# A change to a kernel

A Trainium2 kernel in raw Bass. Each change is traced through the code before it is run; then its result is given, and at the end why.

## The inputs

From the reference program:

~~~python
D_MODEL = 1024
BATCH = 1
SEQ = 512
DEPTH = 2
N_MIXERS = 2
HEAD_DIM = 128
N_MAIN_HEADS = 12
N_MEM_HEADS = 4
N_MEM = 256
INNER = (N_MAIN_HEADS + N_MEM_HEADS) * HEAD_DIM
MAIN_W = N_MAIN_HEADS * HEAD_DIM
MEM_W = N_MEM_HEADS * HEAD_DIM
RET_KEY_DIM = HEAD_DIM // 2
BLOCK_Q = 128
RET_CHUNK = 128
ROPE_BASE = 10000.0
EPS = 1e-6
NEG = -1e30
FOX_IN = 3 * MAIN_W + N_MAIN_HEADS + MEM_W + INNER
RET_IN = 2 * N_MAIN_HEADS * RET_KEY_DIM + MAIN_W + MEM_W + INNER
N_FOX = len(range(0, DEPTH, N_MIXERS))
N_RET = len(range(1, DEPTH, N_MIXERS))
DEPTH_2 = 1
DILATED_PATTERNS = ((128, 1), (512, 4), (2048, 16))
N_GROUPS = len(DILATED_PATTERNS)
HEADS_PER_GROUP = 4
N_HEADS_A = N_GROUPS * HEADS_PER_GROUP
QKV_WIDTH = N_HEADS_A * HEAD_DIM
ATTN_OUT = HEADS_PER_GROUP * HEAD_DIM
CONV_DIM = D_MODEL
CONV_WIDTH = 31
D_FF = 2816
FFN_CONV_WIDTH = 3
N_BUCKETS = 32
MAX_DISTANCE = 2048
IN_WIDTH = 3 * QKV_WIDTH + 2 * CONV_DIM + 2 * D_MODEL
RMS_EPS = 1e-6
LN_EPS = 1e-5
def setup_inputs(seed=0):
    out = dict(first_inputs(seed))
    for name, value in second_inputs(seed + 1).items():
        if name != "x":
            out[name + "_2"] = value
    return out
def setup_inputs(seed=0):
    import zlib
    import numpy as np
    out = dict(_drawn_inputs(seed))
    spreads = {}
    factors = {'mem_norm_g': 8.0, 'b_gate_2': 8.0, 'conv_ln_b_2': 3.381, 'ffn_conv_b_2': 3.38}
    for name, (base, spread) in spreads.items():
        noise = np.random.default_rng([zlib.crc32(name.encode()), seed]).standard_normal(out[name].shape)
        drawn = base * np.exp(spread * noise) if base else spread * noise
        out[name] = __import__('jax').numpy.asarray(drawn.astype(out[name].dtype))
    for name, factor in factors.items():
        out[name] = (out[name] * factor).astype(out[name].dtype)
    return out
~~~

## The kernel

This version passes the check below. Parts that the changes do not touch are left out, as marked.

~~~python
from contextlib import ExitStack
from typing import NamedTuple
import concourse.bass as bass
import numpy as np
from concourse import mybir
F32 = mybir.dt.float32
F32R = mybir.dt.float32r
BF16 = mybir.dt.bfloat16
ALU = mybir.AluOpType
ACT = mybir.ActivationFunctionType
AX = mybir.AxisListType.X
P = 128
S = 512
D = 1024
KC = D // P
NT = S // P
NMEM = 256
MT = NMEM // P
HEADS = 12
# ... lines 20 to 25 left out
DK = P // 2
EPS = 1e-6
LN_EPS = 1e-5
NEG = -1e30
SCALE = float(P) ** -0.5
# ... lines 31 to 33 left out
FFC = 3
D_FF = 2816
FC = D_FF // P
HOT = (384, 256, 256)
HOT_AT, HOT_ALL = (0, 384, 640), 896
# ... lines 39 to 41 left out
BUCKETS = 32
# ... lines 43 to 46 left out
RING = 4
HI_AHEAD, LO_AHEAD = 3, 2
class Phase(NamedTuple):
# ... lines 50 to 57 left out
    def slot(self, par, b):
        return self.place(par, b) % RING
    def g(self, i, k):
        return i * self.ng + (self.G + k)
    def bank(self, k):
        return (self.G + k) % 2
def phases():
    out, B, G = {}, 0, 0
    for name, turns, nb, ng in (
        ("forget", 1, 1, 1), ("fox", HEADS, 4, 4), ("mem0", MEM_HEADS, 4, 4), ("wo0", KC // 2, 4, 2),
        ("ret", HEADS // 2, 6, 6), ("mem1", MEM_HEADS, 4, 4), ("wo1", KC // 2, 4, 2),
        ("glu", KC, 2, 2), ("dil", 1, 9 * JOINED, 9 * JOINED), ("mix", KC, 4, 4),
        ("out", KC // 2, 2, 2), ("up", FC, 2, 2), ("down", KC // 2, 6, 2)):
        out[name] = Phase(B, G, nb, ng)
# ... lines 72 to 77 stand in the diff
V_FINALPRE, V_HALFGATE, V_COLS = 104, 112, 128
def build(nc, t, out):
    PH, TOTAL = phases()
    order = list(PH)
    ctx = ExitStack()
    with ctx:
        def sb(name, shape, dt=F32, scope=ctx):
            return scope.enter_context(nc.sbuf_tensor(name, shape, dt))
        def pb(name):
            return ctx.enter_context(nc.psum_tensor(name, [P, 512], F32))
        def sem(name):
            return ctx.enter_context(nc.semaphore(name))
        X = sb("X", [P, KC, S])
        Hh = sb("Hh", [P, KC, S], F32R)
        Hl = sb("Hl", [P, KC, S], F32R)
        whi = [sb(f"whi{s}", [P, KC, P], F32R) for s in range(RING)]
        with ExitStack() as landing:
            wraw = [sb(f"wraw{s}", [P, KC, P], F32, landing) for s in range(RING)]
        wlo = [sb(f"wlo{s}", [P, KC, P], F32R) for s in range(RING)]
        ident = sb("ident", [P, P])
        mean_d = sb("mean_d", [P, P])
        vec = sb("vec", [P, V_COLS])
        dwT = sb("dwT", [P, KC * CONV + 8])
        ffT = sb("ffT", [P, 4 * 2 * FC])
        rms = sb("rms", [P, S])
        acc = sb("acc", [P, S])
        sq = sb("sq", [P, S])
        sq2 = sb("sq2", [P, S])
        small = sb("small", [P, 208])
# ... lines 107 to 120 stand in the diff
        with ExitStack() as one:
            Oh = sb("Oh", [P, INNER // P, S], F32R, one)
            Ol = sb("Ol", [P, INNER // P, S], F32R, one)
            Mh = sb("Mh", [P, KC, NMEM], F32R, one)
            Ml = sb("Ml", [P, KC, NMEM], F32R, one)
            q = sb("q", [P, S], F32, one)
            k = sb("k", [P, S], F32, one)
            vT = sb("vT", [P, S], F32, one)
# ... lines 129 to 136 left out
            rcos = sb("rcos", [P, S], F32, one)
            rsin = sb("rsin", [P, S], F32, one)
        f_x, f_a, f_b, f_one = probs[0:HEADS, 0:S], probs[0:HEADS, S:2 * S], probsT[0:HEADS, 0:S], probsT[0:HEADS, S:2 * S]
        cbias, cdiag = decay[0], decay[1]
        osq, decayed = (sq2, ob[1]), (probsT, probs)
        maskf, acc2 = sq2[:, 0:P], z[0]
# ... lines 143 to 179 left out
            gelu = sb("gelu", [P, S], F32, three)
        proj = [pb(f"proj{i}") for i in range(2)]
        A = [pb(f"A{i}") for i in range(4)]
        PV = pb("PV")
# ... lines 184 to 189 stand in the diff
        by_layout = lambda x: x.rearrange("p (a b c) -> p a b c", a=2, b=2)
        d_stats = dstat[:, 0:32].rearrange("p (a b k c) -> p a b k c", a=2, b=2, k=2)
        d_m, d_l = d_stats[:, :, :, 0, :], d_stats[:, :, :, 1, :]
# ... lines 193 to 196 left out
        c_dram = nc.dram_tensor("c_scratch", (HEADS, S), F32, kind="Internal").ap()
        b_dram = nc.dram_tensor("bias_scratch", (HEADS, HOT_ALL), F32, kind="Internal").ap()
# ... lines 199 to 205 left out
        w_landed = [sem(f"w_landed{s}") for s in range(RING)]
        w_hi = sem("w_hi")
        w_lo = sem("w_lo")
        w_used = sem("w_used")
        evac = sem("evac")
        in_x, in_mem, in_vec, in_const = sem("in_x"), sem("in_mem"), sem("in_vec"), sem("in_const")
        in_rope, in_bucket, in_c, in_btab = sem("in_rope"), sem("in_bucket"), sem("in_c"), sem("in_btab")
        in_decay = [sem(f"in_decay{e}") for e in range(2)]
        act_turn, sp_turn, dve_turn = sem("act_turn"), sem("sp_turn"), sem("dve_turn")
        c_stored, b_stored, c_masked = sem("c_stored"), sem("b_stored"), sem("c_masked")
        dve_own, act_own = sem("dve_own"), sem("act_own")
        rb_set = sem("rb_set")
        turned0 = sem("turned0")
        taken0 = sem("taken0")
        mem_sq, mem_rms, mem_scaled, mem_turned, mem_hi, mem_lo = (sem(x) for x in ("mem_sq", "mem_rms", "mem_scaled", "mem_turned", "mem_hi", "mem_lo"))
        b_made, b_out, o_last = sem("b_made"), sem("b_out"), sem("o_last")
        h_hi, h_ready = sem("h_hi"), sem("h_ready")
        sq_ready, sq2_ready, acc_done = sem("sq_ready"), sem("sq2_ready"), sem("acc_done")
        stats, rms_ready, sq2_scaled = sem("stats"), sem("rms_ready"), sem("sq2_scaled")
        f_step, f_act, c_ready = sem("f_step"), sem("f_act"), sem("c_ready")
        scores, maxed, exped, normed = sem("scores"), sem("maxed"), sem("exped"), sem("normed")
        turned, probs_out, pv_done, o_done = sem("turned"), sem("probs_out"), sem("pv_done"), sem("o_done")
        v_turned, v_out, z_tanh, gated = sem("v_turned"), sem("v_out"), sem("z_tanh"), sem("gated")
        r_scores, r_decayed, r_pv, r_ob, r_ms, r_rms, r_out = (sem(x) for x in ("r_scores", "r_decayed", "r_pv", "r_ob", "r_ms", "r_rms", "r_out"))
        r_half = sem("r_half")
        r_vturned, r_v, r_swap, r_roped, r_tanh, r_table = (sem(x) for x in ("r_vturned", "r_v", "r_swap", "r_roped", "r_tanh", "r_table"))
        g_tanh, g_in, g_conv = sem("g_tanh"), sem("g_in"), sem("g_conv")
        l_mean, l_centred, l_sq, l_var, l_rms, l_normed, l_tanh, l_gated, l_hi, l_lo = (sem(x) for x in (
            "l_mean", "l_centred", "l_sq", "l_var", "l_rms", "l_normed", "l_tanh", "l_gated", "l_hi", "l_lo"))
        d_scores, d_maxed, d_normed, d_turned, d_out, d_pv = (sem(x) for x in ("d_scores", "d_maxed", "d_normed", "d_turned", "d_out", "d_pv"))
        d_exped, d_stored, d_came, d_diff, d_weights, d_factor = (sem(x) for x in ("d_exped", "d_stored", "d_came", "d_diff", "d_weights", "d_factor"))
        d_vturned, d_v, d_hi, d_lo = sem("d_vturned"), sem("d_v"), sem("d_hi"), sem("d_lo")
# ... lines 238 to 244 stand in the diff
            if not isinstance(value, int) or value > 0:
                eng.wait_ge(s, value)
        def apart(eng, counter):
            eng.sem_inc(counter, 1)
        class Own:
            def __init__(self, eng, s):
                self.eng, self.s, self.base, self.k = eng, s, 0, 0
            def mark(self, ins):
                ins.then_inc(self.s, 1)
                self.k += 1
            def settle(self):
                self.eng.wait_ge(self.s, self.base + self.k)
# ... lines 257 to 313 left out
        PART = ((0, 4 * P), (4 * P, 3 * P), (7 * P, 4 * P), (11 * P, 4 * P))
        SCORE_AT = (((0, 0), (0, P), (1, 0), (1, 2 * P)), ((0, 0), (0, 2 * P), (1, 0), (1, 2 * P)))
# ... lines 316 to 319 left out
        def ret_place(e, j):
            bank, at = ((A[e], 0), (A[2 + e], 0), (PV, 2 * P * e), (A[2 + e], 3 * P))[j]
# ... lines 322 to 325 left out
        def _(sp):
            def load(name, i, b, par=0):
                ph = PH[name]
                n, s = ph.n(i, b), ph.slot(par, b)
                w, col, row, rows = source(name, i, b)
                since(sp, w_used, n - (RING - 1))
# ... lines 332 to 348 stand in the diff
                    continue
                pars = pairs(name)
                with sp.Fori(0, TURNS[name] // pars) as h:
                    for par in range(pars):
                        for b in range(PH[name].nb):
                            load(name, h * pars + par, b, par)
            for x in (0, 1, 2, 3, 4, 6, 5, 7):
                h, i = divmod(x, NT)
                if x in (4, 5):
                    sp.wait_ge(o_dve, x - 3)
                else:
                    sp.wait_ge(o_act, x + 1 if x < 4 else x - 1)
                sp.dma_start(out[0, i * P:(i + 1) * P, h * S:(h + 1) * S],
                             otile[:, i, h * S:(h + 1) * S]).then_inc(stored, 16)
            sp.wait_ge(stored, 16 * 2 * NT)
        @block.gpsimd
        def _(pool):
            def split(name, i, b, par=0):
                ph = PH[name]
                n, s = ph.n(i, b) + LO_AHEAD, (ph.place(par, b) + LO_AHEAD) % RING
                if isinstance(n, int) and n >= TOTAL:
                    return
# ... lines 371 to 398 stand in the diff
                    row = c_dram[0:1, :]
                else:
                    pool.wait_ge(maxed, i)
                    row = c_dram[bass.ds(i, 1), :]
                pool.dma_start(cbias[:], row.broadcast_to([P, S])).then_inc(in_c, 16)
# ... lines 404 to 409 stand in the diff
                for e in range(2):
                    since(pool, r_decayed, 2 * i + (e - 1))
                    src = t["c_decay"][2 * i + e] if isinstance(i, int) else t["c_decay"][bass.ds(2 * i + e, 1)].rearrange("a p n -> (a p) n")
                    pool.dma_start(decay[e][:], src).then_inc(in_decay[e], 16)
                for b in range(6):
                    split("ret", i, b, par)
# ... lines 416 to 434 left out
            pool.wait_ge(b_stored, 16)
            pool.wait_ge(rms_ready, 4)
# ... lines 437 to 446 left out
        def _(act):
            own = Own(act, act_own)
            f = act.activation
            def split(name, i, b, par=0):
                ph = PH[name]
                n, n0 = ph.n(i, b) + HI_AHEAD, ph.place(par, b) + HI_AHEAD
                if isinstance(n, int) and n >= TOTAL:
                    return
                s = n0 % RING
                act.wait_ge(w_landed[s], landed(ph, i, n0, par))
                r = rows_of(name, i, b, HI_AHEAD)
                since(act, w_used, n - (RING - 1))
                f(whi[s][:, 0:r, :], wraw[s][:, 0:r, :], ACT.Copy).then_inc(w_hi, 1)
# ... lines 460 to 462 left out
                act.preload_act_table_set("natural_log_exp_and_others")
            def rms_of(src, dst, k, ready=stats):
                act.wait_ge(ready, k)
# ... lines 466 to 493 stand in the diff
                    act.wait_ge(mem_sq, a)
                f(memsq[:], memin[:, a, :], ACT.Square, accum_out=small[:, 20 + a:21 + a]).then_inc(mem_sq, 1)
            act.wait_ge(mem_sq, MT)
# ... lines 497 to 509 stand in the diff
                    to = probs[:, at[i]:at[i] + widths[i]]
                    f(to, to if widths is FOXW else A[i][:, 0:widths[i]], ACT.Exp, bias=negmax[:, i:i + 1],
                      accum_out=rowsum[:, i:i + 1]).then_inc(exped, 1)
# ... lines 513 to 521 left out
            def z_and_v(name, i, u):
                act.wait_ge(evac, PH[name].g(i, 3) + 1)
                f(ztanh[:], z[0][:], ACT.Tanh, scale=0.5).then_inc(z_tanh, 1)
                act.wait_ge(v_turned, u + 1)
                w = S if name == "fox" else NMEM
                f(vtok[0][:].rearrange("p a b -> p (a b)")[:, 0:w], VT[:, 0:w], ACT.Copy).then_inc(v_out, 1)
            FOXW, FOXAT = [P * (i + 1) for i in range(NT)], [0, 128, 384, 768]
            MEMW, MEMAT = [NMEM] * NT, [NMEM * i for i in range(NT)]
            def softmax_turn(name, i, u, before):
                if before == "ret":
                    ret_tanh(HEADS // 2 - 1, 1)
                    ret_rms(HEADS - 2, 0)
                    ret_rms(HEADS - 1, 1)
                split(name, i, 0)
                if before == "fox":
                    exps(u - 1, FOXW, FOXAT)
                elif before == "mem":
                    exps(u - 1, MEMW, MEMAT)
                split(name, i, 1)
                if before == "mem":
                    copy_probsT(u - 1, before)
                split(name, i, 2)
                if before == "fox":
                    copy_probsT(u - 1, before)
                split(name, i, 3)
                z_and_v(name, i, u)
# ... lines 548 to 596 left out
            def wo_step(name, i, kk):
# ... lines 598 to 609 left out
                f(hc, xc, ACT.Identity, scale=col(V_NORM + 8 if L == 0 else V_FINALPRE)).then_inc(h_hi, 1)
                since(act, acc_done, c + KC * L)
                apart(act, act_turn)
                f(sq[:], xc, ACT.Square).then_inc(sq_ready, 1)
                if L == 1:
                    f(sq2[:], xc, ACT.Square, scale=col(V_FINAL)).then_inc(sq2_ready, 1)
            def wo_turn(name, i, u):
                split(name, i, 0)
                if u:
                    exps(u - 1, MEMW, MEMAT)
                split(name, i, 1)
                if u:
                    copy_probsT(u - 1, "mem")
                split(name, i, 2)
# ... lines 624 to 630 stand in the diff
            softmax_turn("mem0", 0, HEADS, "fox")
            with act.Fori(1, MEM_HEADS) as i:
                softmax_turn("mem0", i, i + HEADS, "mem")
            wo_turn("wo0", 0, HEADS + MEM_HEADS)
# ... lines 635 to 656 left out
            f(rms1[:], VT[:], ACT.Exp, scale=-0.5).then_inc(rms_ready, 1)
# ... lines 658 to 666 left out
            def d_exp(h, lay):
                act.wait_ge(d_maxed, 2 * h + lay + 1)
                for i in range(NT):
                    at, w = unit(lay, i)
                    ins = f(dS[:, at:at + w], dS[:, at:at + w], ACT.Exp, bias=d_neg[:, 4 * lay + i:4 * lay + i + 1],
                            accum_out=dstat[:, 16 * lay + 4 + i:16 * lay + 5 + i])
# ... lines 673 to 681 left out
            def d_norm(h):
# ... lines 683 to 685 left out
                for lay in range(2):
                    for i in range(NT):
                        at, w = unit(lay, i)
                        ins = f(dS[:, at:at + w], dS[:, at:at + w], ACT.Identity, scale=d_top[:, 4 * lay + i:4 * lay + i + 1])
                    ins.then_inc(d_normed, 1)
            def d_copy(h, x, bank):
                act.wait_ge(d_turned, 4 * h + x + 1)
                at, w = PART[x]
# ... lines 694 to 804 left out
            def taps_of(i, tap, b):
                at = tap * 2 * FC + b * FC
# ... lines 807 to 841 left out
            for x in (0, 1, 2, 3, 6, 7):
                h, i = divmod(x, NT)
                act.wait_ge(o_turned, x + 1)
                f(otile[:, i, h * S:(h + 1) * S], piece[x][:], ACT.Copy).then_inc(o_act, 1)
        @block.vector
        def _(dve):
            own = Own(dve, dve_own)
            tt, ts, stt = dve.tensor_tensor, dve.tensor_scalar, dve.scalar_tensor_tensor
            def ch(x, c):
                return x[:, c, :] if isinstance(c, int) else x[:, bass.ds(c, 1), :].rearrange("p a n -> p (a n)")
            def arrived(name, i, b):
                dve.wait_ge(w_used, PH[name].n(i, b) + 1)
# ... lines 854 to 888 stand in the diff
            dve.memset(f_one, 1.0).then_inc(f_step, 1)
# ... lines 890 to 903 stand in the diff
                for i in range(NT):
                    dve.wait_ge(scores, u * 4 + (i + 1))
                    if widths is FOXW:
                        apart(dve, dve_turn)
                        w = i * P
                        if i:
                            dve.tensor_tensor_reduce(probs[:, at[i]:at[i] + w], A[i][:, 0:w], cbias[:, 0:w], 1.0, -3e38,
# ... lines 911 to 920 left out
                ts(negmax, tops, -1.0, None, ALU.mult).then_inc(maxed, 1)
# ... lines 922 to 945 left out
            def softmax_turn(name, i, u, before, head):
                ph = PH[name]
                late = name == "mem0" and before == "fox"
                if before in ("fox", "mem"):
                    softmax(u - 1, *((FOXW, FOXAT) if before == "fox" else (MEMW, MEMAT)))
                    gate_of(u - 1)
                arrived(name, i, 0)
                if before == "ret":
                    ret_gate(HEADS // 2 - 1, 1)
                    dve.wait_ge(r_table, HEADS)
                stt(q[:] if name == "fox" else qm, proj[ph.bank(0)][:], SCALE, rms[:], ALU.mult, ALU.mult).then_inc(evac, 1)
                if before == "ret":
                    ret_out(HEADS - 2, 0)
                    ret_out(HEADS - 1, 1)
                arrived(name, i, 1)
                if name == "fox":
                    tt(k[:], proj[ph.bank(1)][:], rms[:], ALU.mult).then_inc(evac, 1)
                else:
                    dve.tensor_copy(km, proj[ph.bank(1)][:, 0:NMEM]).then_inc(evac, 1)
                arrived(name, i, 2)
                if name == "fox":
                    tt(vT[:], proj[ph.bank(2)][:], rms[:], ALU.mult).then_inc(evac, 1)
                else:
                    dve.tensor_copy(vT[:, 0:NMEM], proj[ph.bank(2)][:, 0:NMEM]).then_inc(evac, 1)
                if before in ("fox", "mem") and not late:
                    head_out(u - 1, head)
                arrived(name, i, 3)
                tt(z[0][:], proj[ph.bank(3)][:], rms[:], ALU.mult).then_inc(evac, 1)
                if late:
                    head_out(u - 1, head)
# ... lines 976 to 1026 left out
            def wo_step(name, i, kk):
# ... lines 1028 to 1035 left out
                tt(ch(X, c), ch(X, c), proj[ph.bank(kk)][:], ALU.add).then_inc(evac, 1)
                dve.wait_ge(h_hi, c + (KC * (L + 1) + 1))
                stt(ch(Hl, c), ch(X, c), col(V_NORM + 8 if L == 0 else V_FINALPRE), ch(Hh, c).bitcast(F32),
                    ALU.mult, ALU.subtract).then_inc(h_ready, 1)
# ... lines 1040 to 1047 left out
                if isinstance(c, int) and c == 0:
                    dve.tensor_copy(acc[:], sq[:]).then_inc(acc_done, 1)
                else:
                    dve.wait_ge(acc_done, c + KC * L)
                    tt(acc[:], acc[:], sq[:], ALU.add).then_inc(acc_done, 1)
            def wo_turn(name, i, u):
                if u:
                    softmax(u - 1, MEMW, MEMAT)
                    gate_of(u - 1)
# ... lines 1057 to 1063 stand in the diff
                softmax_turn("fox", i, i, "fox", i - 1)
            own.after()
            softmax_turn("mem0", 0, HEADS, "fox", HEADS - 1)
            with dve.Fori(1, MEM_HEADS) as i:
                own.turns(1, MEM_HEADS, 4, i)
                softmax_turn("mem0", i, i + HEADS, "mem", i + (HEADS - 1))
# ... lines 1070 to 1073 left out
            dve.wait_ge(rms_ready, 2)
            dve.wait_ge(in_rope, 32)
# ... lines 1076 to 1351 left out
            for step in range(KC + 1):
                if step < KC:
                    c = step
                    stt(Y[:, c, :], Y[:, c, :], vec[:, V_FPOST + c:V_FPOST + c + 1], rms[:], ALU.mult, ALU.mult).then_inc(y_scaled, 1)
                if step:
                    c = step - 1
                    dve.wait_ge(y_scaled, KC + c + 1)
                    tt(X[:, c, :], X[:, c, :], Y[:, c, :], ALU.add).then_inc(x_done, 1)
# ... lines 1360 to 1363 left out
        def _(pe):
            mm = pe.matmul
            def products(name, i, b, kk, acts, n=S, first=True, last=True, chunks=KC, each=None, par=0):
                ph = PH[name]
                s = ph.slot(par, b)
                if first:
                    since(pe, evac, ph.g(i, kk) - 1)
                pe.wait_ge(w_lo, ph.n(i, b) + 1)
                dst = proj[ph.bank(kk)][:, 0:n]
                ah, al, base = acts
                for c in range(chunks):
                    if each:
                        each(c)
                    xh, xl = ah[:, base + c, 0:n], al[:, base + c, 0:n]
                    mm(dst, whi[s][:, c, :], xh, start=(first and c == 0), stop=False)
                    mm(dst, whi[s][:, c, :], xl, start=False, stop=False)
                    ins = mm(dst, wlo[s][:, c, :], xh, start=False, stop=(last and c == chunks - 1))
                ins.then_inc(w_used, 1)
# ... lines 1382 to 1425 stand in the diff
                for i in range(NT):
                    w = P * (i + 1)
                    mm(A[i][:, 0:w], q[:, i * P:(i + 1) * P], k[:, 0:w], start=True, stop=True).then_inc(scores, 1)
            def mem_scores(name, i, u):
                pe.wait_ge(evac, PH[name].g(i, 1) + 1)
                pe.wait_ge(probs_out, u)
                for j in range(NT):
                    mm(A[j][:, 0:NMEM], qm[:, j * P:(j + 1) * P], km, start=True, stop=True).then_inc(scores, 1)
# ... lines 1434 to 1459 left out
            def turn_values(name, i, u):
                pe.wait_ge(evac, PH[name].g(i, 2) + 1)
                since(pe, v_out, u)
                for j in range(NT if name == "fox" else MT):
                    ins = pe.transpose(VT[:, j * P:(j + 1) * P], vT[:, j * P:(j + 1) * P], ident[:])
                ins.then_inc(v_turned, 1)
            def softmax_turn(name, i, u, before):
                acts, n = (H, S) if name == "fox" else (M, NMEM)
                late = name == "mem0" and before == "fox"
                if before == "fox":
                    fox_scores(u - 1)
                elif before == "mem":
                    mem_scores(name, i - 1, u - 1)
                if before:
                    products(name, i, 0, 0, H)
                    products(name, i, 1, 1, acts, n)
                if before in ("fox", "mem") and not late:
                    turn_probs(u - 1, before)
                products(name, i, 2, 2, acts, n)
                if late:
                    turn_probs(u - 1, before)
                elif before in ("fox", "mem"):
                    weigh_values(u - 1, before)
                products(name, i, 3, 3, H)
                if late:
                    weigh_values(u - 1, before)
                turn_values(name, i, u)
            def ret_scores(i):
# ... lines 1488 to 1490 left out
                for e, j in ((0, 0), (1, 0), (0, 2), (1, 1), (0, 1), (1, 3), (0, 3), (1, 2)):
                    rows = slice(DK * e, DK * e + DK)
# ... lines 1493 to 1534 left out
            def wo_turn(name, i, u):
# ... lines 1536 to 1544 left out
                if u:
                    turn_probs(u - 1, "mem")
                for b in range(2):
                    products(name, i, 2 + b, b, (Oh, Ol, KC), first=False, each=last_head if u and b == 0 else None)
# ... lines 1549 to 1555 stand in the diff
            pe.wait_ge(mem_lo, KC)
            softmax_turn("mem0", 0, HEADS, "fox")
            with pe.Fori(1, MEM_HEADS) as i:
                softmax_turn("mem0", i, i + HEADS, "mem")
# ... lines 1560 to 1592 left out
            def d_score(h, lay):
# ... lines 1594 to 1599 left out
                for i in range(NT):
                    bank, col = SCORE_AT[lay][i]
# ... lines 1602 to 1605 left out
                    else:
                        at, w = S - P * (i + 1), unit(0, i)[1]
                        ins = mm(A[bank][:, col:col + w], dq[0][:, i * P:(i + 1) * P], dk[0][:, at:at + w], start=True, stop=True)
                    ins.then_inc(d_scores, 1)
            def d_turn(h, x, bank):
                pe.wait_ge(d_normed, 2 * h + (1 if x < 2 else 2))
                at, w = PART[x]
# ... lines 1613 to 1615 left out
            def d_weigh_band(h):
# ... lines 1617 to 1619 left out
                for i in range(NT):
                    at, w = unit(0, i)
# ... lines 1622 to 1624 left out
            def d_weigh_residues(h, half):
                pe.wait_ge(d_out, 4 * h + 3 + half)
                pe.wait_ge(d_v, GROUPS * (h + 1))
                for r in (2 * half, 2 * half + 1):
                    at, w = unit(1, r)
# ... lines 1630 to 1739 left out
    half = DK // 2
    inv = (1.0 / (f(10000.0) ** (np.arange(half, dtype=f) / f(half)))).astype(f)
    ang = inv[:, None] * np.arange(S, dtype=f)[None, :]
    out["c_cos"] = np.tile(np.cos(ang), (4, 1)).astype(f)
# ... lines 1744 to 1748 left out
    hot = np.zeros((BUCKETS + 1, HOT_ALL), f)
    for g, (window, r, step) in enumerate(((128, 1, 1), (512, 4, 4), (2048, 16, 4))):
# ... lines 1751 to 1777 left out
~~~

## The check

Each version is built for the chip and then run in the instruction-level simulator with its race detector on. The run must end, and the outputs must be finite and agree with the reference within bounds. A version can fail by a data race, a semaphore race, a deadlock, NaN or inf, wrong values, a read of memory that it has not written, or a refusal by the build. The simulator fills memory that was never written with NaN and refuses most reads of bytes that still belong to an earlier tile. The race detector takes semaphore waits and drains, with what follows from them, as order. Queue order serves between TensorE's matmuls and transposes, except in the row-tile case below; on another engine it does not order a compute instruction's write after an earlier compute instruction's read, whatever the distance. It also counts as data races, when nothing orders them, two engines on one PSUM bank and 32-partition quadrant, reads included; two matmuls from different row tiles of one tiling mode into one bank and quadrant; and two Pool instructions in which different Q7 cores both read or both write the same 16 partitions, the cores being counted from each operand's start partition. A wait on an engine's compute instruction covers its earlier compute instructions. Most reads of SBUF or PSUM bytes last written under another tensor's name are refused, padding included.

## Change 1, to the kernel above

~~~diff
--- before.py
+++ after.py
@@ -72,6 +72,7 @@
         B += turns * nb
         G += turns * ng
     return out, B
+X_DVE = 6
 DIL_BLOCKS = ((0, 0), (0, 1), (1, 0), (1, 1), (2, 0), (2, 1), (0, 2), (1, 2), (2, 2))
 V_NORM, V_FINAL, V_MEM, V_BGATE, V_DWB, V_LNG, V_LNB = 0, 16, 24, 32, 48, 56, 64
 V_MPRE, V_MPOST, V_FPRE, V_FPOST, V_ROWS = 72, 80, 88, 96, 104
@@ -107,14 +108,16 @@
         negmax, rowsum, rinv, tops = small[:, 0:4], small[:, 4:8], small[:, 8:12], small[:, 12:16]
         forget_b = small[0:HEADS, 16:17]
         tops8 = small[:, 32:40]
+        x_sums, x_logs, x_roots = small[:, 48:52], small[:, 52:56], small[:, 56:60]
         with ExitStack() as begin:
             xin = sb("xin", [P, NT, D], F32, begin)
             memin = sb("memin", [P, MT, D], F32, begin)
-            vrows = sb("vrows", [V_ROWS, P], F32, begin)
             dwrows = sb("dwrows", [CONV, D], F32, begin)
             ffrows = sb("ffrows", [2 * FC, 4, P], F32, begin)
+            sb("filler0", [P, 512], F32, begin)
             memsq = sb("memsq", [P, D], F32, begin)
-            squared = sb("squared", [P, S], F32, begin)
+            vrows = sb("vrows", [V_ROWS, P], F32, begin)
+            sb("filler1", [P, 2944], F32, begin)
             rb = sb("rb", [BUCKETS + 1, HEADS + 4], F32, begin)[:, 0:HEADS]
             hot = sb("hot", [BUCKETS + 1, HOT_ALL], F32, begin)
             bias_rows = sb("bias_rows", [HEADS, HOT_ALL], F32, begin)
@@ -184,6 +187,7 @@
         VT = pb("VT")
         piece = [*A, *proj, PV, VT]
         swapped = VT[:]
+        x_bank = [*A, VT, PV, A[0], A[1]]
         cval, cgate, conv_sum = A[0][:], A[1][:], A[3][:]
         ff = PV
         d_neg, d_top, d_exps = dstat[:, 32:40], dstat[:, 40:48], dstat[:, 48:64]
@@ -238,7 +242,8 @@
         m_tanh, m_mixed, m_hi, m_lo = sem("m_tanh"), sem("m_mixed"), sem("m_hi"), sem("m_lo")
         u_conv0, u_tanh, u_f, u_hi, u_lo = (sem(x) for x in ("u_conv0", "u_tanh", "u_f", "u_hi", "u_lo"))
         u_gate = sem("u_gate")
-        start_sq, start_sq_used = sem("start_sq"), sem("start_sq_used")
+        x_squared, x_rooted, x_diag, x_spread = sem("x_squared"), sem("x_rooted"), sem("x_diag"), sem("x_spread")
+        in_mask, in_x_late = sem("in_mask"), sem("in_x_late")
         x_done, y_scaled, x_sq, x_sq_used = sem("x_done"), sem("y_scaled"), sem("x_sq"), sem("x_sq_used")
         o_turned, o_act, o_dve, stored = sem("o_turned"), sem("o_act"), sem("o_dve"), sem("stored")
         def since(eng, s, value):
@@ -332,17 +337,40 @@
                 apart(sp, sp_turn)
                 sp.dma_start(wraw[s][:, 0:rows, :], w[:, row:row + rows, bass.ds(col, P)]).then_inc(w_landed[s], 16)
             sp.dma_start(ident[:], t["c_ident"]).then_inc(in_const, 16)
-            for i in range(NT):
-                sp.dma_start(xin[:, i, :], t["x"][0, i * P:(i + 1) * P, :]).then_inc(in_x, 16)
-            load("forget", 0, 0)
+            rows_by = lambda v, names="(a p) -> a p": v.rearrange(names, p=P)
+            sp.dma_start(vrows[V_NORM:V_NORM + 16, :], rows_by(t["norm_g"].rearrange("a n -> (a n)"))).then_inc(in_const, 16)
+            for half in range(2):
+                at = slice(half * S, (half + 1) * S)
+                sp.dma_start(xin[:, :, at], rows_by(t["x"][0], "(a p) n -> p a n")[:, :, at]).then_inc((in_x, in_x_late)[half], 16)
+                if half == 0:
+                    load("forget", 0, 0)
+            for b in range(3):
+                load("fox", 0, b)
+            sp.dma_start(memin[:], rows_by(t["mem"][0], "(a p) n -> p a n")).then_inc(in_mem, 16)
+            for x, row, rows in (("final_norm_g", V_FINAL, 8), ("mem_norm_g", V_MEM, 8),
+                                 ("b_gate_2", V_BGATE, 16), ("conv_dw_b_2", V_DWB, 8), ("conv_ln_g_2", V_LNG, 8),
+                                 ("conv_ln_b_2", V_LNB, 8), ("norm_mix_pre_2", V_MPRE, 8),
+                                 ("norm_mix_post_2", V_MPOST, 8), ("norm_ffn_pre_2", V_FPRE, 8),
+                                 ("norm_ffn_post_2", V_FPOST, 8)):
+                v = t[x]
+                v = v.rearrange("a n -> (a n)") if len(v.shape) == 2 else v
+                sp.dma_start(vrows[row:row + rows, :], rows_by(v)).then_inc(in_vec, 16)
+            sp.dma_start(forget_b, t["fox_b_f"].rearrange("a h -> h a")).then_inc(in_vec, 16)
+            sp.wait_ge(rb_set, 1)
+            sp.dma_start(rb[0:BUCKETS, :], t["rel_bias_2"]).then_inc(in_bucket, 16)
+            sp.dma_start(hot[:], t["c_bucket"]).then_inc(in_bucket, 16)
+            sp.dma_start(dwrows[:], t["conv_dw_w_2"][0]).then_inc(in_bucket, 16)
+            for c in range(FFC):
+                sp.dma_start(ffrows[:, c, :], rows_by(t["ffn_conv_w_2"][0, c])).then_inc(in_bucket, 16)
+            sp.dma_start(ffrows[:, 3, :], rows_by(t["ffn_conv_b_2"][0])).then_inc(in_bucket, 16)
+            sp.dma_start(maskf, t["c_mask"]).then_inc(in_mask, 16)
             for name in order[1:]:
                 if TURNS[name] == 1:
                     for b in range(PH[name].nb):
                         load(name, 0, b)
                     continue
                 if name == "fox":
-                    for b in range(4):
-                        load(name, 0, b)
+                    load(name, 0, 3)
                     with sp.Fori(1, TURNS[name]) as i:
                         for b in range(4):
                             load(name, i, b)
@@ -371,28 +399,19 @@
                 r = rows_of(name, i, b, LO_AHEAD)
                 pool.wait_ge(w_hi, n + 1)
                 pool.tensor_tensor(wlo[s][:, 0:r, :], wraw[s][:, 0:r, :], whi[s][:, 0:r, :].bitcast(F32), ALU.subtract).then_inc(w_lo, 1)
-            pool.wait_ge(in_x, 16 * NT)
-            pool.dma_start(memin[:], t["mem"][0].rearrange("(a p) n -> p a n", p=P)).then_inc(in_mem, 16)
-            pool.dma_start(dwrows[:], t["conv_dw_w_2"][0]).then_inc(in_bucket, 16)
-            for c in range(FFC):
-                pool.dma_start(ffrows[:, c, :], t["ffn_conv_w_2"][0, c].rearrange("(a p) -> a p", p=P)).then_inc(in_bucket, 16)
-            pool.dma_start(ffrows[:, 3, :], t["ffn_conv_b_2"][0].rearrange("(a p) -> a p", p=P)).then_inc(in_bucket, 16)
             pool.memset(rb[:], 1.0).then_inc(rb_set, 1)
-            pool.wait_ge(rb_set, 1)
-            pool.dma_start(rb[0:BUCKETS, :], t["rel_bias_2"]).then_inc(in_bucket, 16)
-            pool.dma_start(hot[:], t["c_bucket"]).then_inc(in_bucket, 16)
             for n in range(LO_AHEAD):
                 pool.wait_ge(w_hi, n + 1)
                 pool.tensor_tensor(wlo[n][:], wraw[n][:], whi[n][:].bitcast(F32), ALU.subtract).then_inc(w_lo, 1)
             split("forget", 0, 0)
-            pool.wait_ge(b_out, 2)
-            pool.dma_start(b_dram, bias_rows[:]).then_inc(b_stored, 16)
-            pool.dma_start(rcos[:], t["c_cos"]).then_inc(in_rope, 16)
-            pool.dma_start(rsin[:], t["c_sin"]).then_inc(in_rope, 16)
             def fox_turn(i):
                 split("fox", i, 0)
                 split("fox", i, 1)
                 if isinstance(i, int) and i == 0:
+                    pool.wait_ge(b_out, 2)
+                    pool.dma_start(b_dram, bias_rows[:]).then_inc(b_stored, 16)
+                    pool.dma_start(rcos[:], t["c_cos"]).then_inc(in_rope, 16)
+                    pool.dma_start(rsin[:], t["c_sin"]).then_inc(in_rope, 16)
                     pool.wait_ge(c_ready, 1)
                     pool.dma_start(c_dram, f_b).then_inc(c_stored, 16)
                     pool.wait_ge(c_stored, 16)
@@ -404,6 +423,8 @@
                 split("fox", i, 2)
                 split("fox", i, 3)
                 pool.wait_ge(in_c, i * 16 + 16)
+                if isinstance(i, int) and i == 0:
+                    pool.wait_ge(in_mask, 16)
                 pool.tensor_tensor(cdiag[:].rearrange("p (a b) -> p a b", a=NT), cbias[:].rearrange("p (a b) -> p a b", a=NT),
                                    maskf.unsqueeze(1).broadcast_to([P, NT, P]), ALU.add).then_inc(c_masked, 1)
             def ret_turn(i, par):
@@ -466,28 +487,37 @@
                 own.mark(f(src[:], src[:], ACT.Ln, bias=EPS))
                 own.settle()
                 f(dst[:], src[:], ACT.Exp, scale=-0.5).then_inc(rms_ready, 1)
-            for x, row, rows in (("norm_g", V_NORM, 16), ("final_norm_g", V_FINAL, 8), ("mem_norm_g", V_MEM, 8),
-                                 ("b_gate_2", V_BGATE, 16), ("conv_dw_b_2", V_DWB, 8), ("conv_ln_g_2", V_LNG, 8),
-                                 ("conv_ln_b_2", V_LNB, 8), ("norm_mix_pre_2", V_MPRE, 8),
-                                 ("norm_mix_post_2", V_MPOST, 8), ("norm_ffn_pre_2", V_FPRE, 8),
-                                 ("norm_ffn_post_2", V_FPOST, 8)):
-                v = t[x]
-                v = v.rearrange("a n -> (a n)") if len(v.shape) == 2 else v
-                act.dma_start(vrows[row:row + rows, :], v.rearrange("(a p) -> a p", p=P)).then_inc(in_vec, 16)
-            act.dma_start(forget_b, t["fox_b_f"].rearrange("a h -> h a")).then_inc(in_vec, 16)
-            act.dma_start(maskf, t["c_mask"]).then_inc(in_const, 16)
-            for n in range(HI_AHEAD):
+            def first_hi(n):
                 act.wait_ge(w_landed[n], 16)
                 f(whi[n][:], wraw[n][:], ACT.Copy).then_inc(w_hi, 1)
-            act.wait_ge(taken0, 1)
-            for c in range(KC):
+            def first_h(c):
                 act.wait_ge(x_done, c + 1)
                 f(Hh[:, c, :], X[:, c, :], ACT.Identity, scale=vec[:, V_NORM + c:V_NORM + c + 1]).then_inc(h_hi, 1)
-                since(act, start_sq_used, c - 1)
-                f((sq, squared)[c % 2][:], X[:, c, :], ACT.Square).then_inc(start_sq, 1)
             logs()
-            rms_of(VT, rms, KC, start_sq_used)
+            first_hi(0)
+            act.wait_ge(taken0, 1)
+            for c in range(4):
+                first_h(c)
+            first_hi(1)
+            for c in range(4, X_DVE):
+                first_h(c)
+            first_hi(2)
+            for c in range(X_DVE, KC):
+                act.wait_ge(turned0, 2 + c)
+                f(X[:, c, :], x_bank[c][:], ACT.Copy).then_inc(x_done, 1)
+                first_h(c)
             split("forget", 0, 0)
+            act.wait_ge(in_x, 16)
+            act.wait_ge(in_x_late, 16)
+            for i in range(NT):
+                if i:
+                    act.wait_ge(x_squared, i)
+                f(memsq[:], xin[:, i, :], ACT.Square, accum_out=x_sums[:, i:i + 1]).then_inc(x_squared, 1)
+            act.wait_ge(x_squared, NT)
+            own.mark(f(x_logs, x_sums, ACT.Ln, scale=1.0 / D, bias=EPS))
+            own.settle()
+            f(x_roots, x_logs, ACT.Exp, scale=-0.5).then_inc(x_rooted, 1)
+            split("fox", 0, 0)
             act.wait_ge(in_mem, 16)
             for a in range(MT):
                 if a:
@@ -497,13 +527,14 @@
             own.mark(f(small[:, 22:24], small[:, 20:22], ACT.Ln, scale=1.0 / D, bias=EPS))
             own.settle()
             f(small[:, 24:26], small[:, 22:24], ACT.Exp, scale=-0.5).then_inc(mem_rms, 1)
-            for c in range(KC):
-                act.wait_ge(mem_turned, c + 1)
-                f(Mh[:, c, :], A[c % 4][:, 0:NMEM], ACT.Identity, scale=vec[:, V_MEM + c:V_MEM + c + 1]).then_inc(mem_hi, 1)
+            split("fox", 0, 1)
             act.wait_ge(f_step, 2)
             f(f_b, f_a, ACT.Exp).then_inc(f_act, 1)
             act.wait_ge(f_act, 1)
             f(f_a, f_b, ACT.Ln, bias=1.0).then_inc(f_act, 1)
+            def mem_high(c):
+                act.wait_ge(mem_turned, c + 1)
+                f(Mh[:, c, :], A[c % 4][:, 0:NMEM], ACT.Identity, scale=vec[:, V_MEM + c:V_MEM + c + 1]).then_inc(mem_hi, 1)
             def exps(u, widths, at):
                 act.wait_ge(maxed, u + 1)
                 for i in range(NT):
@@ -624,7 +655,12 @@
                 wo_step(name, i, 0)
                 split(name, i, 3)
                 wo_step(name, i, 1)
-            softmax_turn("fox", 0, 0, None)
+            split("fox", 0, 2)
+            act.wait_ge(taken0, 2)
+            for c in range(KC):
+                mem_high(c)
+            split("fox", 0, 3)
+            z_and_v("fox", 0, 0)
             softmax_turn("fox", 1, 1, "fox")
             with act.Fori(2, HEADS) as i:
                 softmax_turn("fox", i, i, "fox")
@@ -854,35 +890,36 @@
             dve.memset(mean_d[:], 1.0 / D)
             dve.memset(tops8, -3e38)
             dve.wait_ge(turned0, 1)
-            own.mark(dve.tensor_copy(vec[:, 0:V_ROWS], PV[:, 0:V_ROWS]))
+            dve.tensor_copy(vec[:, 0:16], PV[:, 0:16]).then_inc(taken0, 1)
+            def take_x(c):
+                dve.wait_ge(turned0, 2 + c)
+                dve.tensor_copy(X[:, c, :], x_bank[c][:]).then_inc(x_done, 1)
+            def first_low(c):
+                dve.wait_ge(h_hi, c + 1)
+                stt(Hl[:, c, :], x_bank[c][:], vec[:, V_NORM + c:V_NORM + c + 1], Hh[:, c, :].bitcast(F32),
+                    ALU.mult, ALU.subtract).then_inc(h_ready, 1)
+            take_x(0)
+            take_x(1)
+            dve.wait_ge(taken0, 1)
+            for c in range(KC):
+                if c + 2 < X_DVE:
+                    take_x(c + 2)
+                first_low(c)
+            arrived("forget", 0, 0)
+            dve.tensor_copy(f_x, proj[PH["forget"].bank(0)][0:HEADS, :]).then_inc(evac, 1)
+            dve.wait_ge(x_rooted, 1)
+            tt(sq[:].rearrange("p (a b) -> p a b", a=NT), ident[:].unsqueeze(1).broadcast_to([P, NT, P]),
+               x_roots.unsqueeze(2).broadcast_to([P, NT, P]), ALU.mult).then_inc(x_diag, 1)
+            dve.wait_ge(x_spread, 1)
+            ts(rms[:], A[3][:], float(D), None, ALU.mult).then_inc(rms_ready, 1)
+            dve.wait_ge(rms_ready, 1)
+            fox = PH["fox"]
+            arrived("fox", 0, 0)
+            stt(q[:], proj[fox.bank(0)][:], SCALE, rms[:], ALU.mult, ALU.mult).then_inc(evac, 1)
+            dve.wait_ge(evac, 1)
+            own.mark(tt(f_x, f_x, rms[0:HEADS, :], ALU.mult))
             own.settle()
-            tt(vec[:, V_FINALPRE:V_FINALPRE + 8], vec[:, V_FINAL:V_FINAL + 8], vec[:, V_MPRE:V_MPRE + 8], ALU.mult)
-            ts(vec[:, V_HALFGATE:V_HALFGATE + 16], vec[:, V_BGATE:V_BGATE + 16], 0.5, None, ALU.mult).then_inc(taken0, 1)
-            for step in range(KC + 1):
-                if step < KC:
-                    c = step
-                    dve.wait_ge(turned0, 2 + c)
-                    dve.tensor_copy(X[:, c, :], A[c % 4][:]).then_inc(x_done, 1)
-                if step:
-                    c = step - 1
-                    dve.wait_ge(h_hi, c + 1)
-                    stt(Hl[:, c, :], X[:, c, :], vec[:, V_NORM + c:V_NORM + c + 1], Hh[:, c, :].bitcast(F32),
-                        ALU.mult, ALU.subtract).then_inc(h_ready, 1)
-            dve.wait_ge(rms_ready, 1)
-            arrived("forget", 0, 0)
-            tt(f_x, proj[PH["forget"].bank(0)][0:HEADS, :], rms[0:HEADS, :], ALU.mult).then_inc(evac, 1)
-            dve.wait_ge(mem_rms, 1)
-            for a in range(MT):
-                ts(memin[:, a, :], memin[:, a, :], small[:, 24 + a:25 + a], None, ALU.mult).then_inc(mem_scaled, 1)
-            for c in range(KC):
-                dve.wait_ge(mem_hi, c + 1)
-                stt(Ml[:, c, :], A[c % 4][:, 0:NMEM], vec[:, V_MEM + c:V_MEM + c + 1], Mh[:, c, :].bitcast(F32),
-                    ALU.mult, ALU.subtract).then_inc(mem_lo, 1)
-            for x in range(2):
-                dve.wait_ge(b_made, x + 1)
-                dve.tensor_copy(bias_rows[:, x * 448:(x + 1) * 448], A[x][0:HEADS, 0:448]).then_inc(b_out, 1)
-            dve.wait_ge(evac, 1)
-            dve.wait_ge(in_vec, 16 * 12)
+            dve.wait_ge(in_vec, 16 * 11)
             own.mark(ts(f_x, f_x, forget_b, None, ALU.add))
             own.settle()
             own.mark(ts(f_a, f_x, -1.0, None, ALU.mult))
@@ -890,14 +927,39 @@
             own.settle()
             tt(f_a, f_a, f_x, ALU.min).then_inc(f_step, 1)
             own.mark(ts(f_x, f_x, 0.0, None, ALU.min))
+            dve.wait_ge(mem_rms, 1)
+            for a in range(MT):
+                ts(memin[:, a, :], memin[:, a, :], small[:, 24 + a:25 + a], None, ALU.mult).then_inc(mem_scaled, 1)
+            arrived("fox", 0, 1)
+            tt(k[:], proj[fox.bank(1)][:], rms[:], ALU.mult).then_inc(evac, 1)
+            dve.wait_ge(turned0, 2 + KC)
+            own.mark(dve.tensor_copy(vec[:, 16:V_ROWS], A[2][:, 16:V_ROWS]))
             own.settle()
+            tt(vec[:, V_FINALPRE:V_FINALPRE + 8], vec[:, V_FINAL:V_FINAL + 8], vec[:, V_MPRE:V_MPRE + 8], ALU.mult)
+            ts(vec[:, V_HALFGATE:V_HALFGATE + 16], vec[:, V_BGATE:V_BGATE + 16], 0.5, None, ALU.mult).then_inc(taken0, 1)
+            for x in range(2):
+                dve.wait_ge(b_made, x + 1)
+                dve.tensor_copy(bias_rows[:, x * 448:(x + 1) * 448], (VT, PV)[x][0:HEADS, 0:448]).then_inc(b_out, 1)
             dve.wait_ge(f_act, 2)
             tt(f_a, f_a, f_x, ALU.subtract).then_inc(f_step, 1)
             dve.wait_ge(f_step, 3)
             dve.tensor_tensor_scan(f_b, f_one, f_a, 0.0, ALU.mult, ALU.add).then_inc(c_ready, 1)
-            dve.wait_ge(turned0, 2 + KC)
+            def mem_low(c):
+                dve.wait_ge(mem_hi, c + 1)
+                stt(Ml[:, c, :], A[c % 4][:, 0:NMEM], vec[:, V_MEM + c:V_MEM + c + 1], Mh[:, c, :].bitcast(F32),
+                    ALU.mult, ALU.subtract).then_inc(mem_lo, 1)
+            dve.wait_ge(taken0, 2)
+            for c in range(4):
+                mem_low(c)
+            arrived("fox", 0, 2)
+            tt(vT[:], proj[fox.bank(2)][:], rms[:], ALU.mult).then_inc(evac, 1)
+            dve.wait_ge(turned0, 3 + KC)
             ts(dwT[:, 0:KC * CONV], PV[:, 0:KC * CONV], 0.5, None, ALU.mult)
             dve.tensor_copy(ffT[:], PV[:, 256:256 + 8 * FC]).then_inc(taken0, 1)
+            for c in range(4, KC):
+                mem_low(c)
+            arrived("fox", 0, 3)
+            tt(z[0][:], proj[fox.bank(3)][:], rms[:], ALU.mult).then_inc(evac, 1)
             def softmax(u, widths, at):
                 if widths is FOXW:
                     dve.wait_ge(c_masked, u + 1)
@@ -1057,7 +1119,6 @@
                     head_out(u - 1, INNER // P - 1, True)
                 wo_step(name, i, 0)
                 wo_step(name, i, 1)
-            softmax_turn("fox", 0, 0, None, 0)
             softmax_turn("fox", 1, 1, "fox", 0)
             with dve.Fori(2, HEADS) as i:
                 own.turns(2, HEADS, 5, i)
@@ -1382,44 +1443,79 @@
             H = (Hh, Hl, 0)
             M = (Mh, Ml, 0)
             pe.wait_ge(in_const, 32)
-            pe.wait_ge(in_vec, 16 * 12)
-            pe.transpose(PV[:, 0:V_ROWS], vrows[:], ident[0:V_ROWS, 0:V_ROWS]).then_inc(turned0, 1)
-            pe.wait_ge(in_x, 16 * NT)
+            pe.transpose(PV[:, 0:16], vrows[0:16, :], ident[0:16, 0:16]).then_inc(turned0, 1)
+            def turn_x(c):
+                pe.wait_ge(in_x if c < 4 else in_x_late, 16)
+                if c == 5:
+                    pe.wait_ge(taken0, 1)
+                if c > 5:
+                    pe.wait_ge(h_ready, c - 5)
+                for i in range(NT):
+                    ins = pe.transpose(x_bank[c][:, i * P:(i + 1) * P], xin[:, i, c * P:(c + 1) * P], ident[:])
+                ins.then_inc(turned0, 1)
+            to_forget, to_q = proj[PH["forget"].bank(0)][:], proj[PH["fox"].bank(0)][:]
+            s_forget, s_q = PH["forget"].slot(0, 0), PH["fox"].slot(0, 0)
+            def forget_part(c):
+                pe.wait_ge(h_ready, c + 1)
+                mm(to_forget, whi[s_forget][:, c, :], Hh[:, c, :], start=(c == 0), stop=False)
+                mm(to_forget, whi[s_forget][:, c, :], Hl[:, c, :], start=False, stop=False)
+                ins = mm(to_forget, wlo[s_forget][:, c, :], Hh[:, c, :], start=False, stop=(c == KC - 1))
+                if c == KC - 1:
+                    ins.then_inc(w_used, 1)
+            def query_part(c):
+                mm(to_q, whi[s_q][:, c, :], Hh[:, c, :], start=(c == 0), stop=False)
+                mm(to_q, whi[s_q][:, c, :], Hl[:, c, :], start=False, stop=False)
+            for c in range(6):
+                turn_x(c)
+            pe.wait_ge(w_lo, 1)
+            forget_part(0)
+            turn_x(6)
+            forget_part(1)
+            turn_x(7)
+            pe.wait_ge(w_hi, 2)
+            for c in range(2, KC):
+                forget_part(c)
+                query_part(c - 2)
+            query_part(KC - 2)
+            query_part(KC - 1)
+            pe.wait_ge(w_lo, 2)
             for c in range(KC):
-                if c > 3:
-                    pe.wait_ge(x_done, c - 3)
-                for i in range(NT):
-                    ins = pe.transpose(A[c % 4][:, i * P:(i + 1) * P], xin[:, i, c * P:(c + 1) * P], ident[:])
-                ins.then_inc(turned0, 1)
-            def square_in(c):
-                pe.wait_ge(start_sq, c + 1)
-                ins = mm(VT[:], mean_d[:], (sq, squared)[c % 2][:], start=(c == 0), stop=(c == KC - 1))
-                ins.then_inc(start_sq_used, 1)
-                pe.wait_ge(h_ready, c + 1)
-            products("forget", 0, 0, 0, H, each=square_in)
-            products("fox", 0, 0, 0, H)
-            products("fox", 0, 1, 1, H)
-            pe.wait_ge(mem_scaled, MT)
-            for c in range(KC):
-                if c == 0:
-                    pe.wait_ge(x_done, KC)
-                if c >= 4:
-                    pe.wait_ge(mem_lo, c - 3)
+                ins = mm(to_q, wlo[s_q][:, c, :], Hh[:, c, :], start=False, stop=(c == KC - 1))
+            ins.then_inc(w_used, 1)
+            def spread_roots(c):
+                if c == 3:
+                    pe.wait_ge(x_diag, 1)
+                    mm(A[3][:], mean_d[:], sq[:], start=True, stop=True).then_inc(x_spread, 1)
+            products("fox", 0, 1, 1, H, each=spread_roots)
+            pe.wait_ge(in_vec, 16 * 11)
+            pe.transpose(A[2][:, 0:V_ROWS], vrows[:], ident[0:V_ROWS, 0:V_ROWS]).then_inc(turned0, 1)
+            pe.wait_ge(in_bucket, 16 * 7)
+            for x in range(2):
+                mm((VT, PV)[x][0:HEADS, 0:448], rb[:], hot[:, x * 448:(x + 1) * 448], start=True, stop=True).then_inc(b_made, 1)
+            def turn_mem(c):
                 for a in range(MT):
                     ins = pe.transpose(A[c % 4][:, a * P:(a + 1) * P], memin[:, a, c * P:(c + 1) * P], ident[:])
                 ins.then_inc(mem_turned, 1)
-            pe.wait_ge(in_bucket, 16 * 7)
-            for x in range(2):
-                pe.wait_ge(mem_lo, 5 + x)
-                mm(A[x][0:HEADS, 0:448], rb[:], hot[:, x * 448:(x + 1) * 448], start=True, stop=True).then_inc(b_made, 1)
-            pe.wait_ge(taken0, 1)
+            def first_mem(c):
+                if c == 5:
+                    pe.wait_ge(mem_scaled, MT)
+                    pe.wait_ge(taken0, 2)
+                    pe.wait_ge(rms_ready, 1)
+                    for x in range(4):
+                        turn_mem(x)
+            products("fox", 0, 2, 2, H, each=first_mem)
+            pe.wait_ge(b_out, 2)
             for c in range(KC):
                 pe.transpose(PV[:, c * CONV:(c + 1) * CONV], dwrows[:, c * P:(c + 1) * P], ident[0:CONV, 0:CONV])
             for c in range(4):
                 ins = pe.transpose(PV[:, 256 + c * 2 * FC:256 + (c + 1) * 2 * FC], ffrows[:, c, :], ident[0:2 * FC, 0:2 * FC])
             ins.then_inc(turned0, 1)
-            pe.wait_ge(b_out, 2)
-            pe.wait_ge(taken0, 2)
+            def last_mem(c):
+                if c == 4:
+                    for x in range(4, KC):
+                        pe.wait_ge(mem_lo, x - 3)
+                        turn_mem(x)
+            products("fox", 0, 3, 3, H, each=last_mem)
             def fox_scores(u):
                 pe.wait_ge(evac, PH["fox"].g(u, 1) + 1)
                 since(pe, probs_out, u)
@@ -1549,7 +1645,9 @@
             def statistics(k, bank=VT, source=acc):
                 pe.wait_ge(acc_done, k)
                 mm(bank[:], mean_d[:], source[:], start=True, stop=True).then_inc(stats, 1)
-            softmax_turn("fox", 0, 0, None)
+            turn_values("fox", 0, 0)
+            pe.wait_ge(mem_lo, KC)
+            pe.wait_ge(taken0, 3)
             softmax_turn("fox", 1, 1, "fox")
             with pe.Fori(2, HEADS) as i:
                 softmax_turn("fox", i, i, "fox")
~~~

### Trace

1. Hunks in order.
- `X_DVE = 6` is added.
- `small[:, 48:60]` gains `x_sums`, `x_logs`, `x_roots`. The start-up SBUF scope is reordered with two fillers, and `squared` goes.
- `x_bank` maps the eight x chunks to A0-A3, VT, PV, A0, A1.
- Six semaphores are added and two removed.
- SP takes the start-up DMAs; `x` arrives in two halves.
- Pool loses those DMAs, moves the `b_dram` and rope DMAs into fox turn 0, and waits on `in_mask`.
- ACT interleaves weight splits, Hh, x copies, row-wise squares of `xin`, and memory work.
- DVE reorders the start and computes `rms` from a spread diagonal.
- PE interleaves forget with query, adds `spread_roots`, and puts memory transposes inside `products`.
- The three `softmax_turn("fox", 0, 0, None)` calls are unrolled.

2. SBUF layout, bytes from the scope's base: `xin` 0-16384, `memin` to 24576, `dwrows` to 28672, `ffrows` to 30720, filler0 to 32768, `memsq` to 36864, `vrows` to 37376, filler1 to 49152, `rb` to 49216, `hot` to 52800, `bias_rows` to 56384. In the next scope `Oh` is 0-32768, `Ol` 32768-65536, and `Mh`, `Ml`, `q`, `k`, `vT` follow. Does early `q`, `k`, `vT` or `Mh` land on live start-up data? No, 56384 is below 65536. Head 0 output overlays `xin` and `memsq`; the reads of `xin` and the writes of `memsq` precede `x_rooted` and `mem_rms`, which DVE awaits. `bias_rows` now lies under `Ol` heads 9-11. Its store still precedes the `c_dram` store that Pool awaits, as it did when it lay under heads 4-5; the printed lines show no wait on `b_stored` itself before those heads, and `head_out` is left out.

3. DMA counts. `in_const`: ident and `norm_g` make 32. `in_vec`: ten rows plus `forget_b` make 11, and both waits say `16 * 11`. `in_bucket`: `rel_bias_2`, `hot`, `dwrows`, three ffn rows and the bias make 7. The x halves have separate semaphores, so neither can fill the other's count, the hazard the Trainium skill's DMA page warns of for a shared semaphore. `maskf` has `in_mask`, awaited by Pool before its first read. `rb` is written after `rb_set`. All close.

4. Weight ring. Forget is n=0 in slot 0; fox blocks are n=1..4 in slots 1, 2, 3, 0. SP loads n=1..3 with no wait and n=4 after `w_used` 1. ACT produces n=0, 1, 2 in `first_hi`, n=3 in `split("forget", 0, 0)`, n=4..7 in the four fox splits. Pool follows with n=0, 1, 2, then 3 and 4 before its `b_out` wait. PE needs `w_lo` 5 at most in turn 0, and Pool reaches that before blocking. `query_part` reads only `whi[1]`, after `w_hi` 2; `wlo[1]` is read after `w_lo` 2.

5. x chunks in PSUM. `turned0` is 1 for the vector rows, then 2..9. DVE takes chunks 0..5. For c=0 `take_x` writes X, ACT makes Hh after `x_done` 1, and `first_low(0)` reads A0 after `h_hi` 1. `turn_x(5)` rewrites PV after `taken0` 1. `turn_x(6)` rewrites A0 after `h_ready` 1, chunk 7 rewrites A1 after `h_ready` 2. Could ACT and DVE read one bank together at c=6? ACT copies A0, waits for its own `x_done` 7, then increments `h_hi` to 7; DVE's `first_low(6)` waits `h_hi` 7, so the copy is over. Could increments of `x_done` from two engines mix? ACT awaited 6 in `first_h(5)` before adding the seventh. Closed.

6. Forget and query. They accumulate in `proj[0]` and `proj[1]`, separate banks, each with `start` on its first matmul only, so one clear cannot hit the other's bits. `query_part(c - 2)` follows the `h_ready` wait for c. `w_used` rises to 1 on the last forget matmul and 2 on the last query matmul, matching both `arrived` calls. `evac` then runs 1 (forget), 2 q, 3 k, 4 vT, 5 z. `products` for k=1, 2, 3 waits for 1, 2, 3. `turn_values` needs 4, `z_and_v` needs 5.

7. The root spread. `sq[p, a, b] = ident[p, b] * x_roots[p, a]`; multiplying by 1/D over partitions and then by D returns the root of token a*128+b, the layout of `xin`. Square sums use `scale=1.0 / D, bias=EPS`. `memsq` rewrites wait on `x_squared`, and the Ln and Exp are separated by `own.settle()`. The target A3 was last read by `first_low(3)`; PE has awaited `h_ready` 8. `turn_mem(3)` rewrites A3 only after `rms_ready` 1. The value is right.

8. Forget gate chain. Raw projections go to `f_x`; the scaling waits for `evac` 1 and `rms_ready` 1 and is settled before the bias add. The min on `f_x` is marked, and the later settle after the `vec` copy covers it before `tt(f_a, f_a, f_x, ALU.subtract)`. `f_step` values 1, 2, 3 keep their places.

9. Banks A2, VT, PV. The 104-row transpose goes to A2 as `turned0` 10; DVE copies columns 16..103 and raises `taken0` to 2, which gates `turn_mem`. Bias products go to VT and PV after `h_ready` 8; PE awaits `b_out` 2 before writing `PV` again. `turned0` 11 gates the `dwT` copy, `taken0` 3 gates head 0's use of PV. `VT` is next written by `turn_values`, after `b_out` 2.

10. Is there a cycle? PE in block 2 at c=5 needs `mem_scaled` 2: DVE needs `mem_rms` from ACT, which has by then needed only `w_used` 1. DVE then awaits `w_used` 3, `turned0` 10, `b_made`, all already issued by PE, then `f_act` 2: ACT's split of n=5 needs `w_used` 2 and SP's load of n=5. ACT next needs `w_used` 3 and `taken0` 2. PE in block 3 at c=4 needs `mem_lo` 1..4; DVE's first four `mem_low` come before its waits on `w_used` 4 and `turned0` 11, which PE passed before block 3. ACT's `mem_high(4)` waits on PE, which waits only on `mem_lo` 1. The last four then complete. No cycle.

11. Memory banks. `mem_low(c)` waits on `mem_hi` c+1, so ACT and DVE do not meet in a bank; PE reuses A0-A3 after the matching `mem_lo`. `fox_scores(0)` comes after `mem_lo` 8. A `stt` with `x_bank` has one PSUM input, legal by the Trainium skill's PSUM page. Pool touches no PSUM.

12. Weighing. No ordering, count, value or address fault was found. The riskiest new access is ACT's A0 copy in the shared x banks, closed by `dve.wait_ge(h_hi, c + 1)` after ACT's `x_done` wait. The residual doubt is `bias_rows` under later `Ol` heads, whose ordering lines are partly left out. The forecast is a pass.

Verdict before the run: it passes the check (chance of passing: 80 in 100).

### Result

The version passed the check. It also gave the right result on a Trainium2 chip.

## Why change 1 passed

A near version failed with a semaphore race:

~~~text
SemaphoreRace: PE (I-5671) waits for semaphore $108 in_x >= 16, which can be met by SP (I-54) (incremented it to 16) and also by SP (I-57) (incremented it to 32): on hardware the wait may pass after either.
~~~

From that version to this one:

~~~diff
--- before.py
+++ after.py
@@ -244,5 +244,5 @@
         u_gate = sem("u_gate")
         x_squared, x_rooted, x_diag, x_spread = sem("x_squared"), sem("x_rooted"), sem("x_diag"), sem("x_spread")
-        in_mask = sem("in_mask")
+        in_mask, in_x_late = sem("in_mask"), sem("in_x_late")
         x_done, y_scaled, x_sq, x_sq_used = sem("x_done"), sem("y_scaled"), sem("x_sq"), sem("x_sq_used")
         o_turned, o_act, o_dve, stored = sem("o_turned"), sem("o_act"), sem("o_dve"), sem("stored")
@@ -342,5 +342,5 @@
             for half in range(2):
                 at = slice(half * S, (half + 1) * S)
-                sp.dma_start(xin[:, :, at], rows_by(t["x"][0], "(a p) n -> p a n")[:, :, at]).then_inc(in_x, 16)
+                sp.dma_start(xin[:, :, at], rows_by(t["x"][0], "(a p) n -> p a n")[:, :, at]).then_inc((in_x, in_x_late)[half], 16)
                 if half == 0:
                     load("forget", 0, 0)
@@ -508,5 +508,6 @@
                 first_h(c)
             split("forget", 0, 0)
-            act.wait_ge(in_x, 32)
+            act.wait_ge(in_x, 16)
+            act.wait_ge(in_x_late, 16)
             for i in range(NT):
                 if i:
@@ -1445,5 +1446,5 @@
             pe.transpose(PV[:, 0:16], vrows[0:16, :], ident[0:16, 0:16]).then_inc(turned0, 1)
             def turn_x(c):
-                pe.wait_ge(in_x, 16 if c < 4 else 32)
+                pe.wait_ge(in_x if c < 4 else in_x_late, 16)
                 if c == 5:
                     pe.wait_ge(taken0, 1)
~~~

The place the near version broke is the two-half load of `xin`. SP issues two DMAs into `xin` in the `half` loop, and PE starts transposing after the first. The line that keeps it right is `.then_inc((in_x, in_x_late)[half], 16)`, paired with `pe.wait_ge(in_x if c < 4 else in_x_late, 16)`.

In the near version both halves incremented `in_x`, and `turn_x` waited for 16 when `c < 4`. Nothing makes the second DMA wait for the first, so either may supply the 16. The message says this: PE's wait for `in_x >= 16` can be met by SP (I-54) and also by SP (I-57). The two are the two halves, the only DMAs that increment `in_x`.

The rule is in the message and in the Trainium skill's DMA page: completion is not FIFO per issuing engine, and two DMAs in flight on one semaphore can fill each other's count. On a chip chunk 0 could then be transposed from bytes of `xin` not yet landed (not run).

With two semaphores, each 16 means one whole half. ACT, which squares full rows, waits for both: `act.wait_ge(in_x, 16)` and `act.wait_ge(in_x_late, 16)`. Totals such as `in_vec` at `16 * 11` and `in_bucket` at `16 * 7` are safe because they wait for every increment.

The trace in hindsight. The forecast was right. Step 3 decided it: "The x halves have separate semaphores, so neither can fill the other's count" is what the near version's failure confirms. Step 12 ranked "ACT's A0 copy" as the riskiest access; the run of the near version points at the `in_x` split.

Step 10 says "`mem_low` come before its waits on `w_used` 4 and `turned0` 11"; `arrived("fox", 0, 2)` waits for n + 1 = 3 + 1 = 4, so those values hold. So do the words "DVE then awaits `w_used` 3, `turned0` 10, `b_made`, all already issued by PE": `w_used` 3 ends block 1, and `turned0` 10 and `b_made` follow it, all before block 2.

Step 2's doubt about `bias_rows` under `Ol` rested on the left-out `head_out`; the pass settles it for the simulator.

To carry over. When one load is split so that a consumer can start on the first part, check that each increment a wait does not count is on another semaphore, or is ordered after that wait or after the increments it counts, and that a consumer of the whole waits for all the parts.
